# A change to a kernel

A Trainium2 kernel in Tile for eight cores. Each change is traced through the code before it is run; then its result is given, and at the end why.

## The inputs

From the reference program:

~~~python
D_MODEL = 1024
BATCH = 1
SEQ = 512
DEPTH = 1
CHUNK = 64
POOL_WINDOWS = (2, 4, 8, 16)
POOL_GROUPS = len(POOL_WINDOWS)
D_POOL = D_MODEL // 2
POOL_GC = D_POOL // POOL_GROUPS
RWKV_HEAD = 64
D_RWKV = D_MODEL
RWKV_HEADS = D_RWKV // RWKV_HEAD
D_DECAY_LORA = 64
D_AAA_LORA = 64
D_GATE_LORA = 160
D_FF = 4 * D_MODEL
N_BRANCH = 2
D_SHIFTED = 3 * D_RWKV + D_DECAY_LORA + D_AAA_LORA + D_GATE_LORA
D_IN = D_POOL + D_SHIFTED + N_BRANCH * D_MODEL
SHIFT_SPLITS = (D_RWKV, 2 * D_RWKV, 3 * D_RWKV, 3 * D_RWKV + D_DECAY_LORA,
                3 * D_RWKV + D_DECAY_LORA + D_AAA_LORA)
ALPHA = (2 * DEPTH) ** 0.25
BETA = (8 * DEPTH) ** -0.25
LN_EPS = 1e-5
GN_EPS = 64e-5
kernel_name = "hybrid_pool_rwkv7_adaln_deepnorm"
_drawn_inputs = setup_float32
def setup_float32(seed: int = 0) -> dict:
    key = jax.random.key(0)
    ks = jax.random.split(key, 28)
    L = DEPTH
    def nrm(k, shape, scale):
        return jax.random.normal(k, shape, jnp.float32) * scale
    return {
        "x": nrm(ks[0], (BATCH, SEQ, D_MODEL), 1.0),
        "c": nrm(ks[1], (BATCH, D_MODEL), 1.0),
        "w_ada": nrm(ks[2], (L, D_MODEL, 6 * D_MODEL), 0.5 * D_MODEL ** -0.5),
        "b_ada": nrm(ks[3], (L, 6 * D_MODEL), 0.02),
        "w_in": nrm(ks[4], (L, D_MODEL, D_IN), D_MODEL ** -0.5),
        "mu_shift": jax.random.uniform(ks[5], (L, D_SHIFTED), jnp.float32),
        "pool_mix": nrm(ks[6], (L, POOL_GROUPS, POOL_GC, POOL_GC), POOL_GC ** -0.5),
        "pool_scale": 1.0 + nrm(ks[7], (L, D_POOL), 0.1),
        "w_pool_up": nrm(ks[8], (L, D_POOL, D_MODEL), D_POOL ** -0.5),
        "w0": jax.random.uniform(ks[9], (L, D_RWKV), jnp.float32, -4.0, 1.0),
        "w_decay_up": nrm(ks[10], (L, D_DECAY_LORA, D_RWKV), 0.5 * D_DECAY_LORA ** -0.5),
        "a0": nrm(ks[11], (L, D_RWKV), 0.5),
        "w_aaa_up": nrm(ks[12], (L, D_AAA_LORA, D_RWKV), 0.5 * D_AAA_LORA ** -0.5),
        "w_gate_up": nrm(ks[13], (L, D_GATE_LORA, D_RWKV), D_GATE_LORA ** -0.5),
        "k_k": 0.85 + nrm(ks[14], (L, D_RWKV), 0.05),
        "k_a": 1.0 + nrm(ks[15], (L, D_RWKV), 0.05),
        "r_k": nrm(ks[16], (L, RWKV_HEADS, RWKV_HEAD), 0.1),
        "gn_g": 1.0 + nrm(ks[17], (L, D_RWKV), 0.05),
        "gn_b": nrm(ks[18], (L, D_RWKV), 0.02),
        "w_rwkv_up": nrm(ks[19], (L, D_RWKV, D_MODEL), D_RWKV ** -0.5),
        "w_out": nrm(ks[20], (L, D_MODEL, D_MODEL), BETA * D_MODEL ** -0.5),
        "ln1_g": 1.0 + nrm(ks[21], (L, D_MODEL), 0.05),
        "ln1_b": nrm(ks[22], (L, D_MODEL), 0.02),
        "w_ff1": nrm(ks[23], (L, D_MODEL, D_FF), D_MODEL ** -0.5),
        "w_ff2": nrm(ks[24], (L, D_FF, D_MODEL), BETA * D_FF ** -0.5),
        "ln2_g": 1.0 + nrm(ks[25], (L, D_MODEL), 0.05),
        "ln2_b": nrm(ks[26], (L, D_MODEL), 0.02),
    }
def setup_float32(seed=0):
    import zlib
    import numpy as np
    out = dict(_drawn_inputs(seed))
    spreads = {}
    factors = {'w_decay_up': 5.059,
     'k_k': 8.0,
     'k_a': 5.424,
     'gn_g': 7.825,
     'gn_b': 28.394,
     'ln1_b': 2.713,
     'ln2_b': 2.806,
     'pool_scale': 3.348}
    for name, (base, spread) in spreads.items():
        noise = np.random.default_rng([zlib.crc32(name.encode()), seed]).standard_normal(out[name].shape)
        drawn = base * np.exp(spread * noise) if base else spread * noise
        out[name] = __import__('jax').numpy.asarray(drawn.astype(out[name].dtype))
    for name, factor in factors.items():
        out[name] = (out[name] * factor).astype(out[name].dtype)
    return out
def setup_inputs():
    return {k: jnp.asarray(v).astype(jnp.bfloat16) for k, v in setup_float32(0).items()}
~~~

## The kernel

This version passes the check below. Parts that the changes do not touch are left out, as marked.

~~~python
import math
import numpy as np
import concourse.bass as bass
import concourse.tile as tile
from concourse import mybir
AF = mybir.ActivationFunctionType
ALU = mybir.AluOpType
BF = mybir.dt.bfloat16
F32 = mybir.dt.float32
AX = ("core_a", "core_b", "hbm")
GROUPS = [list(range(8))]
ALPHA = 2.0 ** 0.25
LN_EPS = 1e-5
GN_EPS = 64e-5
E05 = math.exp(-0.5)
# ... lines 16 to 25 left out
def _consts():
    i = np.arange(128)
    same_head = (i[:, None] // 64) == (i[None, :] // 64)
    ident = np.eye(128)
    ones_h = same_head.astype(np.float64)
# ... lines 31 to 46 left out
    return ident, np.concatenate(cols, axis=1)
class _Ordered:
    def __init__(self, tc, eng):
        self.tc, self.eng, self.on, self.last = tc, eng, False, None
    def __getattr__(self, name):
        f = getattr(self.eng, name)
        def call(*a, **k):
            r = f(*a, **k)
            if self.on and hasattr(r, "ins"):
                if self.last is not None:
                    self.tc.add_manual_dep(r.ins, self.last.ins.name, mybir.DependencyInfo(mybir.DependencyClass.NoSync, mybir.DependencyReason.DATA), reason="issue order")
# ... lines 58 to 60 left out
def kernel(tc, ins, outs):
# ... lines 62 to 66 left out
    t_cb = nc.inline_tensor(cb_np.astype(bf16), name="c_cb")
# ... lines 68 to 75 left out
    SY = nc.sync
    V, S_, T_, P_ = (_Ordered(tc, e) for e in (nc.vector, nc.scalar, nc.tensor, nc.gpsimd))
# ... lines 78 to 81 left out
    with tc.sbuf_pool(name="keep", bufs=1) as keep, tc.psum_pool(name="ps", bufs=1) as pp:
        cnt = [0]
        stack = ExitStack()
        cur = [stack.enter_context(tc.sbuf_pool(name="phase_a", bufs=1))]
        def sb(shape, dt=BF, tag=None, bufs=1):
            cnt[0] += 1
            if tag:
                return cur[0].tile(shape, dt, name=f"t{cnt[0]}", tag=tag, bufs=bufs)
            return cur[0].tile(shape, dt, name=f"t{cnt[0]}")
        def kp(shape, dt=BF):
            cnt[0] += 1
            return keep.tile(shape, dt, name=f"k{cnt[0]}")
        def ps(shape, dt=F32):
            cnt[0] += 1
            return pp.tile(shape, dt, name=f"p{cnt[0]}", tag="ps", bufs=8)
        def const(val):
            t = kp([128, 1], F32)
# ... lines 99 to 104 stand in the diff
                    tc.add_manual_dep(d.ins, g.ins.name, mybir.DependencyInfo(mybir.DependencyClass.Sync, mybir.DependencyReason.DATA), reason="load order")
            return d
        cT = sb([128, 1])
        SY.dma_start(out=cT[:], in_=ins["c"][0].rearrange("(p o) -> p o", o=1))
        wada = sb([128, 2048], tag="wa")
# ... lines 110 to 135 stand in the diff
        invc_ = sb([128, 257], F32)
        invc = invc_[:, 0:256].rearrange("p (a b) -> p a b", a=4)
        hm = invc_[:, 256:257]
        wkvr = sb([128, 3, 8, 128], tag="wp1")
        wk, wv, wr = (wkvr[:, i] for i in range(3))
        wda = sb([128, 128])
        NCB = 512 + 8 * 64 + 128
        cb = kp([128, NCB])
        g2b = kp([128, 2, 512])
        wg = sb([128, 2, 128])
        wgt = sb([128, 2, 8, 128])
        wpool = sb([128, 8, 512])
        pmix = sb([128, 4, 128])
        wada2 = [sb([128, 2048]), sb([128, 2048])]
        wru = kp([128, 8, 1024])
        wout = kp([128, 8, 1024])
        wf1 = kp([128, 8, 512])
        wf2 = kp([128, 4, 1024])
        SY.dma_start(out=invc_[:], in_=t_inv[bass.ds(pid_s, 1), :].to_broadcast([128, 257]))
        def loads1(gate):
            def ld(**kw):
                return after(SY.dma_start(**kw), gate)
            ld(out=wlo[:, 4:8, 0:288], in_=lo_src[:, 4:8])
            ld(out=wk, in_=dcols(512 + 1024))
        def loads1b(gate):
            def ld(**kw):
                return after(SY.dma_start(**kw), gate)
            ld(out=wda[0:64, :], in_=ins["w_decay_up"][0])
            ld(out=wda[64:128, :], in_=ins["w_aaa_up"][0])
            ld(out=cb[:, 0:128], in_=t_cb[:, 0:128])
        def loads2(gate):
            hist = [None, None, None]
            def ld(**kw):
                d = after(SY.dma_start(**kw), gate, hist[-3])
                hist.append(d)
            def small(**kw):
# ... lines 172 to 179 stand in the diff
                small(out=prow2[row:row + 8, :], in_=v1(nm, 8))
            for row, nm in ((8, "gn_g"), (9, "gn_b")):
                small(out=prow2[row:row + 1, :], in_=v1(nm, 1))
# ... lines 183 to 190 stand in the diff
            return hist, ld
        comb = cb[:, 1024:1152]
        ones_h, cen, j64, onesm = (cb[:, i * 128:(i + 1) * 128] for i in range(4))
        mD, mDT, mE1T, mE2T, mUP, mUPI, mID, mUPN = (cb[:, 512 + i * 64:512 + (i + 1) * 64] for i in range(8))
        bc8 = lambda m: m.unsqueeze(1).to_broadcast([128, 8, 64])
        c05 = const(0.5)
        c_one = const(1.0)
        c_lneps = const(LN_EPS)
        c_gneps = const(GN_EPS)
        c_nb = const(1e-28 * 2.0 ** 30)
        c_15 = const(15.0 * math.log(2.0))
        def gather(dst, src, pattern, rearr=False):
            with tc.collective(replica_groups=GROUPS, shared_outs=[dst], sems=1) as cc:
                (r,) = cc.sems
                if rearr:
                    inc = cc.remote_dma_broadcast_einops(dst, src, remote_sem=r, rearrange=pattern)
                else:
                    inc = cc.remote_dma_broadcast_einops(dst, src, remote_sem=r, repeat=pattern)
                cc.wait_inc(r, inc, acquire=[dst])
        S_.preload_act_table_set("sigmoid_and_others")
# ... lines 211 to 216 stand in the diff
            p = ps([128, 512])
            for j in range(n):
                g = T_.matmul(p[:, j:j + 1], lhsT=wcol(j), rhs=cond[:], start=True, stop=True)
# ... lines 220 to 224 left out
            gather(allp[:], part[:], "R p f -> S p R f")
            return allp
        def modsum(allp, n):
            tot = sb([128, n], F32)
            V.tensor_reduce(out=tot[:], in_=allp[:].rearrange("p r j -> p j r"), axis=mybir.AxisListType.X, op=ALU.add)
            return tot
        mod1a = modpart(lambda j: wada[:, j * 128:(j + 1) * 128], 16)
        P_.memset(wlo[:, :, 288:384], 0.0)
        pxoh = [ps([128, 5, 64], BF), ps([128, 3, 64], BF)]
        BY_ACT = (3, 6, 7)
        BY_DVE = (0, 1, 2, 4, 5)
        pxo = lambda b: pxoh[1][:, BY_ACT.index(b), :] if b in BY_ACT else pxoh[0][:, BY_DVE.index(b), :]
        pxh = ps([128, 8, 16], BF)
        for b in range(8):
# ... lines 239 to 251 stand in the diff
        oka = sb([128, 1], F32)
        mod1 = modsum(mod1a, 16)
        sc1 = sb([128, 8], F32)
        V.scalar_tensor_tensor(out=sc1[:], in0=mod1[:, 8:16], scalar=1.0, in1=bada(1), op0=ALU.add, op1=ALU.add)
        sh1 = sb([128, 8], F32)
        V.tensor_tensor(out=sh1[:], in0=mod1[:, 0:8], in1=bada(0), op=ALU.add)
# ... lines 258 to 261 left out
        hTh = [sb([128, 8, 4, 64]) for i in range(2)]
        def own(b, act):
            if act:
                return S_.activation(hmod[:, b, :], pxo(b), AF.Identity, bias=sh1[:, b:b + 1], scale=sc1[:, b:b + 1])
            else:
# ... lines 267 to 275 stand in the diff
        cc = front.__enter__()
        incs = [cc.remote_dma_broadcast_einops(hTh[i][:].rearrange("p r k t -> p r (k t)"), hmod[:, i * 4:i * 4 + 4, :].rearrange("p k t -> p (k t)"),
                                               remote_sem=cc.sems[i], repeat="R p f -> S p R f") for i in range(2)]
        cc.wait_inc(cc.sems[0], incs[0], acquire=[hTh[0][:]])
# ... lines 280 to 285 stand in the diff
        def xo_evac():
            S_.activation(xo[:, 0:3], pxoh[0][:, 0:3], AF.Copy, scale=ALPHA)
            S_.activation(xo[:, 4:6], pxoh[0][:, 3:5], AF.Copy, scale=ALPHA)
            S_.activation(xo[:, 3:4], pxoh[1][:, 0:1], AF.Copy, scale=ALPHA)
            S_.activation(xo[:, 6:8], pxoh[1][:, 1:3], AF.Copy, scale=ALPHA)
        pwarm = ps([128, 512])
        for _ in range(6):
            T_.matmul(pwarm[:, 0:256], lhsT=ident[:], rhs=hmod[:, 0:4, :], start=True, stop=True)
        pl = [ps([128, 80]) for _ in range(3)]
# ... lines 295 to 319 stand in the diff
        P_.memset(smask[:, :, 0:1], 0.0)
        def proj(w, hf, ks=range(8), p=None):
            p = p or ps([128, 256])
            for k in ks:
                T_.matmul(p[:], lhsT=w[:, k, :], rhs=hTh[k // 4][:, hf * 4:hf * 4 + 4, k % 4, :], start=k == 0, stop=k == 7)
            return p
        flp = lambda t: t.rearrange("p a b -> p (a b)")
        fl = lambda t: t[:].rearrange("p a b -> p (a b)")
        half = lambda dt=BF, tag=None: sb([128, 4, 64], dt, tag=tag)
        hsl = lambda hf: slice(hf * 256, hf * 256 + 256)
        VEC = lambda n, dt=BF, tag=None: [[half(dt, tag and f"{tag}{i}{f}") for f in HF] for i in range(n)]
        tA, tB = sb([128, 513], F32), sb([128, 513], F32)
        for t in (tA, tB):
            P_.memset(t[:, 0:1], 0.0)
        def shift_s(p, t, i, hf):
            S_.activation(t[:, 1 + 256 * hf:257 + 256 * hf], p[:], AF.Copy, scale=col(i))
        def shift_v(p, t, i, hf, o):
            V.scalar_tensor_tensor(out=fl(o), in0=p[:], scalar=omu[:, i:i + 1], in1=t[:, hsl(hf)], op0=ALU.mult, op1=ALU.add)
        ksq, kk, km, rinv, rim = VEC(5, tag="sv")
        k0, v0, r0, sa, k2, E3, kkn, at, bn, bt, kt, rt, bp, kq, dP = VEC(15)
        sgz, L = VEC(2, F32)
# ... lines 341 to 377 stand in the diff
                    p = ps([128, 256])
                    for i in range(4):
# ... lines 380 to 405 stand in the diff
            elif n == 1:
                V.tensor_tensor(out=fl(kkn[hf]), in0=fl(kk[hf]), in1=fl(rim[hf]), op=ALU.mult)
            elif n == 2:
                V.tensor_tensor(out=fl(bn[hf]), in0=fl(kkn[hf]), in1=fl(sa[hf]), op=ALU.mult)
            elif n == 3:
# ... lines 411 to 417 stand in the diff
            ppo = ps([128, 4, 80])
            for g in range(4):
                for k in range(8):
                    T_.matmul(ppo[:, g, :], lhsT=wpool[:, k, g * 128:(g + 1) * 128], rhs=hown[:, k, :], start=k == 0, stop=k == 7)
                if g == 3:
                    S_.copy(u[:], ppo[:])
                yield
        filler = fill_gen()
        def fill(n=1):
            for _ in range(n):
                next(filler, None)
        def big(w, nm):
            for h in range(4):
                ld(out=w[:, h * 2:h * 2 + 2], in_=ins[nm][0][h * 256:(h + 1) * 256].rearrange("(k p) c -> p k c", p=128))
        big(wru, "w_rwkv_up")
        big(wout, "w_out")
        for h in range(2):
            ld(out=wf1[:, h * 4:h * 4 + 4], in_=ins["w_ff1"][0][h * 512:(h + 1) * 512].rearrange("(k p) c -> p k c", p=128))
        HS = (slice(0, 64), slice(64, 128))
        def hps(dt=F32):
            return ps([128, 4, 64], dt)
        def pairs(hf, terms, dt=F32):
            p = hps(dt)
# ... lines 441 to 446 left out
        idm = lambda h, c: ident[HS[h], HS[h]]
        def evac(p, eng, rot=True):
            o = sb([128, 4, 64], tag="ev", bufs=16) if rot else half()
            if eng is S_:
                S_.copy(o[:], p[:])
# ... lines 452 to 471 left out
        def pl_(o, a, b, op=ALU.mult):
            P_.tensor_tensor(out=o[:], in0=a[:], in1=b, op=op)
        pc2 = kp([128, 64], F32)
        col2 = lambda i: pc2[:, i:i + 1]
        def params():
            ptr2 = ps([128, 128], BF)
            T_.transpose(ptr2[:], prow2[:], ident[:])
            S_.copy(pc2[:], ptr2[:, 0:64])
        gs = sb([128, 512])
        gg = sb([128, 512])
# ... lines 482 to 484 left out
        rk = [half(), half()]
        D2, D2T, D4, D4T, W1, U0, QT, vt, akT, att, akv, btt, ktt, rbT, rkT = ([None, None] for _ in range(15))
        def gate(f):
            pg = ps([128, 256])
            T_.matmul(pg[:], lhsT=wg[:, 0, :], rhs=loa12[:, f * 4:f * 4 + 4, 0, :], start=True, stop=False)
            T_.matmul(pg[:], lhsT=wg[0:32, 1, :], rhs=loa12[0:32, f * 4:f * 4 + 4, 1, :], start=False, stop=True)
            S_.copy(gs[:, hsl(f)], pg[:])
        part2 = sb([128, 32], F32)
        allp2 = sb([128, 8, 32], F32)
        def mod_part2():
            p = ps([128, 32])
            for j in range(32):
                T_.matmul(p[:, j:j + 1], lhsT=wada2[j // 16][:, j % 16 * 128:(j % 16 + 1) * 128], rhs=cond[:], start=True, stop=True)
                if j % 16 == 15:
                    if j == 31:
                        S_.copy(part2[:], p[:])
                    yield
        mp2 = mod_part2()
        def rmask(f):
# ... lines 504 to 506 left out
            pl_(rkT[f], t, bc4(mUPI))
        def qt(f):
            QT[f] = evac(pairs(f, [(idm, tm(rt[f])), (tm(W1[f]), tm(rbT[f]))]), S_, False)
        def bonus(f):
            pb = ps([128, 256])
            T_.matmul(pb[:], lhsT=rkm[:], rhs=fl(rk[f]), start=True, stop=True)
            V.tensor_tensor(out=fl(bv[f]), in0=pb[:], in1=fl(v0[f]), op=ALU.mult)
        def bias(f):
            V.scalar_tensor_tensor(out=fl(bb[f]), in0=fl(bv[f]), scalar=col2(9), in1=gs[:, hsl(f)], op0=ALU.add, op1=ALU.mult)
        def windows():
            s2 = sb([128, 4, 80], F32)
            P_.tensor_tensor(out=s2[:, :, 1:80], in0=u[:, :, 1:80], in1=u[:, :, 0:79], op=ALU.add)
            s4 = sb([128, 4, 80], F32)
            P_.tensor_tensor(out=s4[:, 1:4, 3:80], in0=s2[:, 1:4, 3:80], in1=s2[:, 1:4, 1:78], op=ALU.add)
            s8 = sb([128, 4, 80], F32)
            P_.tensor_tensor(out=s8[:, 2:4, 7:80], in0=s4[:, 2:4, 7:80], in1=s4[:, 2:4, 3:76], op=ALU.add)
            s16 = sb([128, 4, 80], F32)
            P_.tensor_tensor(out=s16[:, 3, 15:80], in0=s8[:, 3, 15:80], in1=s8[:, 3, 7:72], op=ALU.add)
            ms = sb([128, 4, 64], F32)
            for g, t in enumerate((s2, s4, s8, s16)):
                P_.tensor_tensor(out=ms[:, g, :], in0=t[:, g, 16:80], in1=invc[:, g, :], op=ALU.mult)
            mm = sb([128, 4, 64])
            P_.tensor_tensor(out=mm[:], in0=ms[:], in1=u[:, :, 16:80], op=ALU.subtract)
            return mm
        P_.on = True
        wpu = [sb([128, 2, 1024], tag="wp0"), sb([128, 2, 1024], tag="wa")]
        for h in range(2):
            after(P_.dma_start(out=wpu[h][:], in_=ins["w_pool_up"][0][h * 256:(h + 1) * 256].rearrange("(k p) c -> p k c", p=128)), g_e1)
        p1 = pairs(0, [(tm(bt[0]), tm(at[0]))])
# ... lines 536 to 554 stand in the diff
            S_.activation(PTn[:, hf * 4:hf * 4 + 4, :], E1[hf][:, :, 64:65], AF.Copy, scale=-1.0)
        for f in HF:
            pl_(FT[f], DT[f], bc4(mID), ALU.add)
        for f in HF:
            pl_(E1T[f], abS_[f], bc4(mE1T))
        for f in HF:
            pl_(kt[f], k2[f], E3[f][:])
        for f in HF:
            pl_(bp[f], bt[f], PTn[:, f * 4:f * 4 + 4, :].to_broadcast([128, 4, 64]))
        for f in HF:
# ... lines 565 to 579 stand in the diff
            pC = pairs(f, [(idm, tm(FT[f])), (tm(D2[f]), tm(FT[f]))])
# ... lines 581 to 606 stand in the diff
        def cols(t, a):
            return lambda h, c: t[HS[h], c, :].rearrange("p (q b s) -> p q b s", q=2, b=2)[:, :, a, :]
        c4 = lambda t, a: t[:].rearrange("p c (q b s) -> p (c q) b s", q=2, b=2)[:, :, a, :]
        c4p = lambda t: t[:].rearrange("p c (q s) -> p (c q) s", q=2)
        def pairs32(hf, terms):
            p = ps([128, 4, 32])
# ... lines 613 to 616 left out
            return p
        for f in HF:
            pA = pairs32(f, [(tm(E1T[f]), cols(Nn[f], 0))])
# ... lines 620 to 626 stand in the diff
            pA = pairs32(f, [(tm(NT[f]), cols(X1[f], 0))])
            pB = pairs32(f, [(idm, cols(NT[f], 1)), (tm(X1[f]), cols(NT[f], 1))])
            V.tensor_tensor(out=c4(Nn[f], 0), in0=c4p(pA), in1=c4(Nn[f], 0), op=ALU.add)
# ... lines 630 to 636 stand in the diff
        for f in HF:
            pA = pairs32(f, [(tm(E2T[f]), lambda h, c, f=f: Nn[f][HS[h], c, 0:32])])
            V.tensor_copy(X2[f][:, :, 0:32], pA[:])
        for f in HF:
            P_.tensor_tensor(out=dP[f][:], in0=bc4(mID), in1=PTb[f], op=ALU.mult)
# ... lines 642 to 644 left out
        for f in HF:
            pA = pairs32(f, [(tm(X2[f]), lambda h, c, f=f: NT[f][HS[h], c, 32:64])])
            V.tensor_tensor(out=NT[f][:, :, 32:64], in0=pA[:], in1=NT[f][:, :, 32:64], op=ALU.add)
        next(mp2)
# ... lines 649 to 657 stand in the diff
            pA = pairs(f, [(tm(MT[f]), tm(att[f]))])
            pB = pairs(f, [(tm(MT[f]), tm(akv[f]))])
# ... lines 660 to 665 stand in the diff
        Hs = []
        def gh(f):
            pA = pairs(f, [(tm(W1[f]), tm(btt[f]))])
            vadd(Gm[f], pA, dP[f][:])
            p = pairs(f, [(tm(btt[f]), tm(U0[f])), (tm(ktt[f]), tm(vt[f]))])
            Hs.append(half(F32))
            if f == 0:
                S_.copy(Sst[:, 1, :], p[:, 0, :])
            S_.copy(Hs[f][:], p[:])
        def gn_gen(lo, hi):
            n, f = (hi - lo), lo // 4
            q = slice(lo % 4, lo % 4 + n)
            osq, rst, y1, y2 = (sb([128, 4, 64], tag=f"gn{i}")[:, 0:n, :] for i in range(4))
            gsl = gg[:].rearrange("p (c t) -> p c t", t=64)[:, lo:hi, :]
            S_.square(osq, po[f][:, q, :])
            pvar = hps()[:, 0:n, :]
            T_.matmul(flp(pvar), lhsT=j64, rhs=flp(osq), start=True, stop=True)
            yield
            lnv = sb([128, 256], F32, tag="sh", bufs=3)[:, 0:n * 64]
            S_.activation(lnv, flp(pvar), AF.Ln, bias=c_gneps[:])
            S_.activation(flp(rst), lnv, AF.Exp, scale=-0.5)
            yield
            V.tensor_tensor(out=y1, in0=rst, in1=gsl, op=ALU.mult)
            V.tensor_tensor(out=y2, in0=po[f][:, q, :], in1=y1, op=ALU.mult)
            V.tensor_tensor(out=of[:, lo:hi, :], in0=y2, in1=bb[f][:, q, :], op=ALU.add)
            yield
        nx = lambda g: next(g, None)
        def step(c):
            e = c - 1
            if e:
                V.tensor_tensor(out=Sst[:, c, :], in0=pch[e % 2][:, e // 2, :], in1=Hs[e // 4][:, e % 4, :], op=ALU.add)
# ... lines 697 to 699 left out
        def out1(c):
            f, q = c // 4, c % 4
            for h in range(2):
                o = po[f][HS[h], q, :]
                T_.matmul(o, lhsT=U0[f][HS[h], q, :], rhs=rbT[f][HS[h], q, :], start=True, stop=False)
                T_.matmul(o, lhsT=vt[f][HS[h], q, :], rhs=rkT[f][HS[h], q, :], start=False, stop=c == 0)
# ... lines 706 to 710 left out
        mid = tc.collective(replica_groups=GROUPS, shared_outs=[allp2[:], gal[:], oa[:]], sems=3)
        mc = mid.__enter__()
        pinc = mc.remote_dma_broadcast_einops(allp2[:], part2[:], remote_sem=mc.sems[2], repeat="R p f -> S p R f")
        gh(1)
# ... lines 715 to 766 stand in the diff
        mc.wait_inc(mc.sems[2], pinc, acquire=[allp2[:]])
        mod2 = modsum(allp2, 32)
        mb2 = kp([128, 32], F32)
        V.tensor_tensor(out=mb2[:], in0=mod2[:], in1=pcb[:, 16:48], op=ALU.add)
        g1p = kp([128, 32], F32)
        V.tensor_scalar(out=g1p[:], in0=mb2[:], scalar1=1.0, scalar2=None, op0=ALU.add)
        oinc = mc.remote_dma_broadcast_einops(oa[:], of[:], remote_sem=mc.sems[1], rearrange="R p S f -> S p R f")
        mc.wait_inc(mc.sems[0], ginc, acquire=[gal[:]])
        mc.wait_inc(mc.sems[1], oinc, acquire=[oa[:]])
        mid.__exit__(None, None, None)
        mp = sb([128, 4, 64])
        for g in range(4):
            S_.activation(mp[:, g, :], pmx[:, g, :], AF.Copy, scale=col2(13 + g))
        gt1 = g1p[:, 0:8]
        sh2 = mb2[:, 8:16]
        sc2 = g1p[:, 16:24]
        gt2 = g1p[:, 24:32]
        A2 = kp([128, 8], F32)
        V.tensor_tensor(out=A2[:], in0=pc2[:, 17:25], in1=sc2, op=ALU.mult)
        B2 = kp([128, 8], F32)
        V.tensor_tensor(out=B2[:], in0=pc2[:, 25:33], in1=sc2, op=ALU.mult)
        B2b = kp([128, 8])
        V.tensor_tensor(out=B2b[:], in0=B2[:], in1=sh2, op=ALU.add)
        ag1 = kp([128, 16], F32)
        V.tensor_scalar(out=ag1[:], in0=pc2[:, 17:33], scalar1=ALPHA, scalar2=None, op0=ALU.mult)
        pyp = ps([128, 8, 64])
        for b in range(8):
            for g in range(4):
                T_.matmul(pyp[:, b, :], lhsT=wpu[g // 2][:, g % 2, b * 128:(b + 1) * 128], rhs=mp[:, g, :], start=g == 0, stop=g == 3)
        pb1 = ps([128, 4])
# ... lines 797 to 810 stand in the diff
            for k in range(lo, hi):
                V.tensor_scalar(out=wf1[:, k, :], in0=wf1[:, k, :], scalar1=A2[:, k:k + 1], scalar2=None, op0=ALU.mult)
        scale1(0, 3)
        yp = kp([128, 8, 64])
        V.tensor_tensor(out=yp[:], in0=pyp[:], in1=sg[:, :, 0, :], op=ALU.mult)
        def warm(n, rhs):
            pw = ps([128, 512])
            for _ in range(n):
                T_.matmul(pw[:], lhsT=ident[:], rhs=rhs, start=True, stop=True)
        stack.close()
        stack = ExitStack()
        cur[0] = stack.enter_context(tc.sbuf_pool(name="phase_b", bufs=1, reuse_waits="tile"))
        hl = lambda: [sb([128, 4, 64]) for _ in HF]
        b4 = lambda i: slice(i * 4, i * 4 + 4)
        pyr = [hps(), hps()]
        yr, mi = hl(), hl()
        for i in HF:
            for b in range(4):
                for r in range(8):
                    T_.matmul(pyr[i][:, b, :], lhsT=wru[:, r, (i * 4 + b) * 128:(i * 4 + b + 1) * 128], rhs=oa[:, r, :], start=r == 0, stop=r == 7)
            g_yr = V.tensor_tensor(out=yr[i][:], in0=pyr[i][:], in1=sg[:, b4(i), 1, :], op=ALU.mult)
            V.tensor_tensor(out=mi[i][:], in0=yr[i][:], in1=yp[:, b4(i), :], op=ALU.add)
        for h in range(2):
            after(SY.dma_start(out=wf2[:, h * 2:h * 2 + 2], in_=ins["w_ff2"][0][h * 256:(h + 1) * 256].rearrange("(k p) c -> p k c", p=128)), g_yr)
        for i_, nm in ((0, "ln2_g"), (1, "ln2_b")):
            for h in range(2):
                after(SY.dma_start(out=g2b[h * 64:h * 64 + 64, i_, :], in_=ins[nm][:, h * 512:h * 512 + 512].to_broadcast([64, 512])), g_yr)
        scale1(3, 6)
        pmo = [hps(), hps()]
# ... lines 840 to 842 left out
        pm, pq = ps([128, 64]), ps([128, 64])
# ... lines 844 to 859 left out
        V.tensor_tensor(out=m2[:], in0=pm[:], in1=mu[:], op=ALU.mult)
        var = sb([128, 64], F32)
        V.tensor_tensor(out=var[:], in0=pq[:], in1=m2[:], op=ALU.subtract)
# ... lines 863 to 879 left out
        tail = tc.collective(replica_groups=GROUPS, shared_outs=[a[:] for a in xa + fr + [ya]], sems=9)
        tcc = tail.__enter__()
        r3 = lambda t: t[:].rearrange("p a b c -> p a (b c)")
        xinc = [tcc.remote_dma_broadcast_einops(r3(xa[j]), xn[a // 4][:, a % 4:a % 4 + b - a, :].rearrange("p k t -> p (k t)"),
                                                remote_sem=tcc.sems[j], repeat="R p f -> S p R f") for j, (a, b) in enumerate(xp)]
        for j in range(3):
            tcc.wait_inc(tcc.sems[j], xinc[j], acquire=[xa[j][:]])
# ... lines 887 to 912 left out
        for j, q in enumerate(pieces):
# ... lines 914 to 927 left out
            finc.append(tcc.remote_dma_broadcast_einops(r3(fr[j]), r3(fs[j]), remote_sem=tcc.sems[3 + j], rearrange="R p S f -> S p R f"))
        for j, q in enumerate(pieces):
            tcc.wait_inc(tcc.sems[3 + j], finc[j], acquire=[fr[j][:]])
# ... lines 931 to 941 left out
        V.bn_stats(out=bst[:, 1, :], in_=pt1[:])
        mv = sb([128, 2], F32)
        V.bn_aggr(out=mv[:], in_=bst[:].rearrange("p a b -> p (a b)"))
        V.scalar_tensor_tensor(out=mv[:, 1:2], in0=mv[:, 0:1], scalar=mv[:, 0:1], in1=mv[:, 1:2], op0=ALU.mult, op1=ALU.add)
        pcm = ps([128, 2])
        T_.matmul(pcm[:], lhsT=combf[:], rhs=mv[:], start=True, stop=True)
        nm = sb([128, 2], F32)
        V.tensor_scalar(out=nm[:, 0:1], in0=pcm[:, 0:1], scalar1=-1.0, scalar2=None, op0=ALU.mult)
        V.scalar_tensor_tensor(out=nm[:, 1:2], in0=nm[:, 0:1], scalar=nm[:, 0:1], in1=pcm[:, 1:2], op0=ALU.mult, op1=ALU.subtract)
# ... lines 951 to 955 left out
        V.scalar_tensor_tensor(out=yg[:, 384:512], in0=pt1[:], scalar=nm[:, 0:1], in1=g2b[:, 0, 384:512], op0=ALU.add, op1=ALU.mult)
        V.scalar_tensor_tensor(out=yg[:, 192:384], in0=pt0[:, 192:384], scalar=nm[:, 0:1], in1=g2b[:, 0, 192:384], op0=ALU.add, op1=ALU.mult)
        nmr = sb([128, 1], F32)
        V.tensor_tensor(out=nmr[:], in0=nm[:, 0:1], in1=rs2[:], op=ALU.mult)
        S_.activation(yn[:, 0:192], pt0[:, 0:192], AF.Identity, bias=nmr[:], scale=rs2[:])
        V.scalar_tensor_tensor(out=yt[:, 192:512], in0=yg[:, 192:512], scalar=rs2[:], in1=g2b[:, 1, 192:512], op0=ALU.mult, op1=ALU.add)
        V.tensor_tensor(out=yg[:, 0:192], in0=yn[:, 0:192], in1=g2b[:, 0, 0:192], op=ALU.mult)
        V.tensor_tensor(out=yt[:, 0:192], in0=yg[:, 0:192], in1=g2b[:, 1, 0:192], op=ALU.add)
        yinc = tcc.remote_dma_broadcast_einops(ya[:], yt[:], remote_sem=tcc.sems[8], repeat="R p f -> S p R f")
        tcc.wait_inc(tcc.sems[8], yinc, acquire=[ya[:]])
        tail.__exit__(None, None, None)
        ov = outs[0][0].rearrange("(r t) (h c) -> h t r c", t=64, h=2)
        SY.dma_start(out=ov[0], in_=ya[0:64])
        S_.dma_start(out=ov[1], in_=ya[64:128])
        stack.close()
~~~

## The check

Each version is built for the chip and then run in the instruction-level simulator with its race detector on. The run must end, and the outputs must be finite and agree with the reference within bounds. A version can fail by a data race, a semaphore race, a deadlock, NaN or inf, wrong values, a read of memory that it has not written, or a refusal by the build. The simulator fills memory that was never written with NaN and refuses most reads of bytes that still belong to an earlier tile. Tile gives a tile its slot at its first write; tiles of one tag take their slots in the order in which the code first writes them, while other ready work may be reordered; a deadlock over slots is found when the kernel is built.

## Change 1, to the kernel above

~~~diff
--- before.py
+++ after.py
@@ -99,6 +99,7 @@
             P_.memset(t[:], val)
             return t
         pid_s = SY.partition_id()
+        pid_a = nc.scalar.partition_id()
         def after(d, *gates):
             for g in gates:
                 if g is not None:
@@ -110,26 +111,21 @@
         S_.dma_start(out=wada[:], in_=ins["w_ada"][0][:, 0:2048])
         ident = kp([128, 128])
         S_.dma_start(out=ident[:], in_=t_ident[:, :])
-        prow = sb([128, 128])
+        prow = sb([16, 128])
         prow2 = sb([128, 128])
-        P_.memset(prow[:], 0.0)
-        P_.memset(prow2[:], 0.0)
         v1 = lambda n, k: ins[n][0].rearrange("(a c) -> a c", a=k)
         x_own = sb([64, 1024])
         SY.dma_start(out=x_own[:], in_=ins["x"][0][bass.ds(pid_s * 64, 64), :])
         x_halo = sb([16, 1024])
         SY.dma_start(out=x_halo[:], in_=ins["x"][0][bass.ds((pid_s * 64 + 496) % 512, 16), :])
-        prb = sb([48, 128])
-        P_.dma_start(out=prb[:], in_=v1("b_ada", 48))
-        P_.dma_start(out=prow[10:12, :], in_=ins["mu_shift"][0][3072:3328].rearrange("(a c) -> a c", a=2))
-        P_.dma_start(out=prow[12:13, 0:32], in_=ins["mu_shift"][0:1, 3328:3360])
+        prb = sb([51, 128])
+        P_.memset(prb[:], 0.0)
+        P_.dma_start(out=prb[48:50, :], in_=ins["mu_shift"][0][3072:3328].rearrange("(a c) -> a c", a=2))
+        P_.dma_start(out=prb[50:51, 0:32], in_=ins["mu_shift"][0:1, 3328:3360])
+        P_.dma_start(out=prb[0:48, :], in_=v1("b_ada", 48))
         win = ins["w_in"][0]
         wcols = lambda st, n: win[:, st:st + n].rearrange("(k p) c -> p k c", p=128)
         dcols = lambda st: win[:, bass.ds(pid_s * 128 + st, 128)].rearrange("(k p) c -> p k c", p=128)
-        mu3 = ins["mu_shift"][0][0:3072].rearrange("(s c) -> s c", s=3)
-        SY.dma_start(out=prow[0:3, :], in_=mu3[:, bass.ds(pid_s * 128, 128)])
-        for row, nm in ((3, "w0"), (4, "a0"), (5, "k_k"), (6, "k_a")):
-            SY.dma_start(out=prow[row:row + 1, :], in_=v1(nm, 1))
         wlo = sb([128, 8, 384], tag="wp0")
         lo_src = wcols(3584, 288)
         SY.dma_start(out=wlo[:, 0:4, 0:288], in_=lo_src[:, 0:4])
@@ -172,8 +168,10 @@
                 after(SY.dma_start(**kw), gate)
             ld(out=wgt[:, 0], in_=dcols(3872))
             ld(out=wv, in_=dcols(512 + 2048))
+            small(out=cb[:, 128:NCB], in_=t_cb[:, 128:NCB])
             ld(out=wr, in_=dcols(512))
-            small(out=cb[:, 128:NCB], in_=t_cb[:, 128:NCB])
+            small(out=wg[:, 0, :], in_=ins["w_gate_up"][0][0:128])
+            small(out=wg[0:32, 1, :], in_=ins["w_gate_up"][0][128:160])
             small(out=prow2[7:8, :], in_=ins["r_k"].rearrange("o h n -> o (h n)"))
             small(out=prow2[13:17, :], in_=v1("pool_scale", 4))
             for row, nm in ((17, "ln1_g"), (25, "ln1_b")):
@@ -183,8 +181,6 @@
             ld(out=wgt[:, 1], in_=dcols(3872 + 1024))
             for h in range(2):
                 ld(out=wpool[:, h * 4:h * 4 + 4], in_=win[h * 512:(h + 1) * 512, 0:512].rearrange("(k p) c -> p k c", p=128))
-            small(out=wg[:, 0, :], in_=ins["w_gate_up"][0][0:128])
-            small(out=wg[0:32, 1, :], in_=ins["w_gate_up"][0][128:160])
             for h in range(2):
                 ld(out=wada2[h][:], in_=ins["w_ada"][0][:, 2048 + h * 2048:4096 + h * 2048])
             ld(out=pmix[:], in_=ins["pool_mix"][0].rearrange("g c d -> c g d"))
@@ -211,6 +207,11 @@
         ordered(True)
         ch = sb([128, 1], F32)
         S_.activation(ch[:], cT[:], AF.Sigmoid)
+        P_.memset(prow[:], 0.0)
+        S_.dma_start(out=prow[0:3, :], in_=ins["mu_shift"][0][0:3072].rearrange("(s c) -> s c", s=3)[:, bass.ds(pid_a * 128, 128)])
+        for row, nm in ((3, "w0"), (4, "a0"), (5, "k_k"), (6, "k_a")):
+            S_.dma_start(out=prow[row:row + 1, :], in_=v1(nm, 1))
+        P_.memset(prow2[:], 0.0)
         cond = sb([128, 1])
         V.tensor_tensor(out=cond[:], in0=ch[:], in1=cT[:], op=ALU.mult)
         def modpart(wcol, n):
@@ -239,13 +240,12 @@
             T_.transpose(pxo(b), x_own[:, b * 128:(b + 1) * 128], ident[0:64, 0:64])
         for b in range(8):
             T_.transpose(pxh[:, b, :], x_halo[:, b * 128:(b + 1) * 128], ident[0:16, 0:16])
-        ptb = ps([128, 48], BF)
-        T_.transpose(ptb[:], prb[:], ident[0:48, 0:48])
-        pcb = kp([128, 48], F32)
+        ptb = ps([128, 52], BF)[:, 0:51]
+        T_.transpose(ptb[:], prb[:], ident[0:51, 0:51])
+        pcb = kp([128, 51], F32)
+        omul = sb([128, 3], F32)
         V.tensor_copy(pcb[:], ptb[:])
         bada = lambda s: pcb[:, 8 * s:8 * s + 8]
-        ptr = ps([128, 16], BF)
-        T_.transpose(ptr[:], prow[0:16, :], ident[0:16, 0:16])
         pc = kp([128, 16], F32)
         col = lambda i: pc[:, i:i + 1]
         omu = sb([128, 16], F32)
@@ -267,9 +267,6 @@
                 V.tensor_scalar(out=hmod[:, b, :], in0=pxo(b), scalar1=sc1[:, b:b + 1], scalar2=sh1[:, b:b + 1], op0=ALU.mult, op1=ALU.add)
         for b in range(8):
             own(b, b in BY_ACT)
-        V.tensor_copy(pc[:], ptr[:])
-        V.tensor_scalar(out=omu[:], in0=pc[:, 0:16], scalar1=-1.0, scalar2=1.0, op0=ALU.mult, op1=ALU.add)
-        V.tensor_scalar(out=oka[:], in0=col(6), scalar1=-1.0, scalar2=1.0, op0=ALU.mult, op1=ALU.add)
         loa0 = sb([128, 8, 64])
         loa12 = sb([128, 8, 2, 64])
         front = tc.collective(replica_groups=GROUPS, shared_outs=[hTh[0][:], hTh[1][:], loa0[:], loa12[:]], sems=4)
@@ -280,6 +277,7 @@
         V.tensor_tensor(out=hh[:], in0=pxh[:], in1=bc16(sc1[:]), op=ALU.mult)
         S_.copy(hown[:, :, 16:80], hmod[:])
         V.tensor_tensor(out=hh[:], in0=hh[:], in1=bc16(sh1[:]), op=ALU.add)
+        V.tensor_scalar(out=omul[:], in0=pcb[:, 48:51], scalar1=-1.0, scalar2=1.0, op0=ALU.mult, op1=ALU.add)
         g_own = V.tensor_scalar(out=hown[:, :, 0:16], in0=hh[:], scalar1=hm, scalar2=None, op0=ALU.mult)
         loads1b(g_own)
         xo = kp([128, 8, 64])
@@ -295,25 +293,29 @@
         for m in range(3):
             for k in range(8):
                 T_.matmul(pl[m][:], lhsT=wlo[:, k, m * 128:(m + 1) * 128], rhs=hown[:, k, :], start=k == 0, stop=k == 7)
+        ptr = ps([128, 16], BF)
+        T_.transpose(ptr[:], prow[:], ident[0:16, 0:16])
         lo0 = sb([128, 64])
         lo12 = sb([128, 2, 64])
         lt = sb([128, 3, 64], F32)
         lx = sb([128, 3, 64])
         for m in range(3):
-            S_.activation(lt[:, m, :], pl[m][:, 15:79], AF.Copy, scale=col(10 + m))
-            V.scalar_tensor_tensor(out=lx[:, m, :], in0=pl[m][:, 16:80], scalar=omu[:, 10 + m:11 + m], in1=lt[:, m, :], op0=ALU.mult, op1=ALU.add)
+            S_.activation(lt[:, m, :], pl[m][:, 15:79], AF.Copy, scale=pcb[:, 48 + m:49 + m])
+            V.scalar_tensor_tensor(out=lx[:, m, :], in0=pl[m][:, 16:80], scalar=omul[:, m:m + 1], in1=lt[:, m, :], op0=ALU.mult, op1=ALU.add)
             if m == 0:
                 g_lo = S_.activation(lo0[0:64, :], lx[0:64, 0, :], AF.Tanh)
                 V.tensor_copy(lo0[64:128, :], lx[64:128, 0, :])
         S_.activation(lo12[:], lx[:, 1:3, :], AF.Sigmoid)
+        V.tensor_copy(pc[:], ptr[:])
+        V.tensor_scalar(out=omu[:], in0=pc[:, 0:16], scalar1=-1.0, scalar2=1.0, op0=ALU.mult, op1=ALU.add)
+        V.tensor_scalar(out=oka[:], in0=col(6), scalar1=-1.0, scalar2=1.0, op0=ALU.mult, op1=ALU.add)
         inc = cc.remote_dma_broadcast_einops(loa0[:], lo0[:], remote_sem=cc.sems[2], repeat="R p f -> S p R f")
         cc.wait_inc(cc.sems[1], incs[1], acquire=[hTh[1][:]])
         hist, ld = loads2(g_lo)
+        cc.wait_inc(cc.sems[2], inc, acquire=[loa0[:]])
         inc2 = cc.remote_dma_broadcast_einops(loa12[:].rearrange("p r m t -> p r (m t)"), lo12[:].rearrange("p a b -> p (a b)"), remote_sem=cc.sems[3], repeat="R p f -> S p R f")
-        cc.wait_inc(cc.sems[2], inc, acquire=[loa0[:]])
         cc.wait_inc(cc.sems[3], inc2, acquire=[loa12[:]])
         front.__exit__(None, None, None)
-        xo_evac()
         HF = (0, 1)
         smask = sb([128, 4, 64], F32)
         P_.memset(smask[:], 1.0)
@@ -341,37 +343,11 @@
         E1 = [sb([128, 4, 65]) for _ in HF]
         for hf in HF:
             P_.memset(E1[hf][:, :, 0:1], 1.0)
-        pk = [proj(wk, hf, range(4)) for hf in HF]
-        for _ in range(3):
-            T_.matmul(pwarm[:, 0:256], lhsT=ident[:], rhs=hTh[0][:, 0:1, :, :], start=True, stop=True)
-        for hf in HF:
-            proj(wk, hf, range(4, 8), pk[hf])
-        pz = [ps([128, 256]) for _ in HF]
-        pa = [ps([128, 256]) for _ in HF]
-        for hf in HF:
-            T_.matmul(pz[hf][:], lhsT=wda[0:64, :], rhs=loa0[0:64, hf * 4:hf * 4 + 4], start=True, stop=True)
-            T_.matmul(pa[hf][:], lhsT=wda[64:128, :], rhs=loa0[64:128, hf * 4:hf * 4 + 4], start=True, stop=True)
-        for hf in HF:
-            shift_s(pk[hf], tA, 1, hf)
-        for hf in HF:
-            shift_v(pk[hf], tA, 1, hf, k0[hf])
-        for hf in HF:
-            S_.activation(fl(sgz[hf]), pz[hf][:], AF.Sigmoid, bias=col(3))
-            S_.activation(fl(sa[hf]), pa[hf][:], AF.Sigmoid, bias=col(4))
-        S_.preload_act_table_set("natural_log_exp_and_others")
-        pn = [ps([128, 256]) for _ in HF]
-        for hf in HF:
-            V.tensor_scalar(out=fl(kk[hf]), in0=fl(k0[hf]), scalar1=col(5), scalar2=None, op0=ALU.mult)
-            V.tensor_tensor(out=fl(ksq[hf]), in0=fl(kk[hf]), in1=fl(kk[hf]), op=ALU.mult)
-            T_.matmul(pn[hf][:], lhsT=ones_h, rhs=fl(ksq[hf]), start=True, stop=True)
-        for hf in HF:
-            V.tensor_tensor_scan(out=fl(L[hf]), data0=fl(smask), data1=fl(sgz[hf]), initial=0.0, op0=ALU.mult, op1=ALU.add)
-        for hf in HF:
-            V.tensor_scalar(out=fl(km[hf]), in0=fl(sa[hf]), scalar1=col(6), scalar2=oka[:], op0=ALU.mult, op1=ALU.add)
-            V.tensor_tensor(out=fl(k2[hf]), in0=fl(k0[hf]), in1=fl(km[hf]), op=ALU.mult)
         gsd = sb([128, 8, 2, 64])
         gal = kp([128, 8, 128])
+        sg = gal[:].rearrange("p a (s t) -> p a s t", s=2)
         u = sb([128, 4, 80], F32)
+        sigq = []
         def gates_gen():
             for s in range(2):
                 for hf in HF:
@@ -380,26 +356,23 @@
                         proj(wgt[:, s], hf, range(2 * i, 2 * i + 2), p)
                         if i < 3:
                             yield
-                    yield lambda p=p, s=s, hf=hf: S_.copy(gsd[:, hf * 4:hf * 4 + 4, s, :], p[:].rearrange("p (a b) -> p a b", b=64))
+                    def ev(p=p, s=s, hf=hf):
+                        x = sb([128, 256], F32, tag="gx", bufs=2)
+                        V.tensor_scalar(out=x[:], in0=p[:], scalar1=-80.0, scalar2=None, op0=ALU.max)
+                        sigq.append(lambda: S_.activation(x[:], x[:], AF.Exp, scale=-1.0))
+                        sigq.append(lambda: S_.activation(x[:], x[:], AF.Ln, bias=c_one[:]))
+                        sigq.append(lambda: S_.activation(gsd[:, hf * 4:hf * 4 + 4, s, :], x[:].rearrange("p (a b) -> p a b", b=64), AF.Exp, scale=-1.0))
+                    yield ev
         gates = gates_gen()
+        def sig(n=1):
+            for _ in range(n):
+                if sigq:
+                    sigq.pop(0)()
         def fill_gates(n=1):
             for _ in range(n):
                 ev = next(gates, None)
                 if ev:
                     ev()
-        for _ in range(3):
-            next(gates)
-        gev = [next(gates)]
-        for _ in range(3):
-            next(gates)
-        gev.append(next(gates))
-        for hf in HF:
-            lnn = sb([128, 256], F32, tag="sh", bufs=3)
-            S_.activation(lnn[:], pn[hf][:], AF.Ln, bias=c_nb[:], scale=2.0 ** 30)
-            S_.activation(fl(rinv[hf]), lnn[:], AF.Exp, bias=c_15[:], scale=-0.5)
-            S_.activation(fl(E3[hf]), fl(L[hf]), AF.Exp, scale=E05)
-            g_e1 = S_.activation(E1[hf][:, :, 1:65], L[hf][:], AF.Exp, scale=-E05)
-            gev[hf]()
         def prod(hf, n):
             if n == 0:
                 V.tensor_scalar(out=fl(rim[hf]), in0=fl(rinv[hf]), scalar1=1e12, scalar2=None, op0=ALU.min)
@@ -411,7 +384,49 @@
                 V.tensor_tensor(out=bt[hf][:], in0=bn[hf][:], in1=E3[hf][:], op=ALU.mult)
             else:
                 V.tensor_tensor(out=at[hf][:], in0=kkn[hf][:], in1=E1[hf][:, :, 0:64], op=ALU.mult)
-        for n in range(5):
+        pk = [proj(wk, hf, range(4)) for hf in HF]
+        pz = [ps([128, 256]) for _ in HF]
+        pa = [ps([128, 256]) for _ in HF]
+        for hf in HF:
+            T_.matmul(pz[hf][:], lhsT=wda[0:64, :], rhs=loa0[0:64, hf * 4:hf * 4 + 4], start=True, stop=True)
+        for hf in HF:
+            T_.matmul(pa[hf][:], lhsT=wda[64:128, :], rhs=loa0[64:128, hf * 4:hf * 4 + 4], start=True, stop=True)
+        for hf in HF:
+            proj(wk, hf, range(4, 8), pk[hf])
+        for hf in HF:
+            S_.activation(fl(sgz[hf]), pz[hf][:], AF.Sigmoid, bias=col(3))
+        for hf in HF:
+            S_.activation(fl(sa[hf]), pa[hf][:], AF.Sigmoid, bias=col(4))
+        for hf in HF:
+            shift_s(pk[hf], tA, 1, hf)
+        S_.preload_act_table_set("natural_log_exp_and_others")
+        pn = [ps([128, 256]) for _ in HF]
+        V.tensor_tensor_scan(out=fl(L[0]), data0=fl(smask), data1=fl(sgz[0]), initial=0.0, op0=ALU.mult, op1=ALU.add)
+        for hf in HF:
+            shift_v(pk[hf], tA, 1, hf, k0[hf])
+            V.tensor_scalar(out=fl(kk[hf]), in0=fl(k0[hf]), scalar1=col(5), scalar2=None, op0=ALU.mult)
+            V.tensor_tensor(out=fl(ksq[hf]), in0=fl(kk[hf]), in1=fl(kk[hf]), op=ALU.mult)
+        V.tensor_tensor_scan(out=fl(L[1]), data0=fl(smask), data1=fl(sgz[1]), initial=0.0, op0=ALU.mult, op1=ALU.add)
+        for _ in range(3):
+            next(gates)
+        g0 = next(gates)
+        for hf in HF:
+            T_.matmul(pn[hf][:], lhsT=ones_h, rhs=fl(ksq[hf]), start=True, stop=True)
+        for hf in HF:
+            P_.tensor_scalar(out=fl(km[hf]), in0=fl(sa[hf]), scalar1=col(6), scalar2=oka[:], op0=ALU.mult, op1=ALU.add)
+            P_.tensor_tensor(out=fl(k2[hf]), in0=fl(k0[hf]), in1=fl(km[hf]), op=ALU.mult)
+        for _ in range(3):
+            next(gates)
+        g1 = next(gates)
+        for hf in HF:
+            lnn = sb([128, 256], F32, tag="sh", bufs=3)
+            S_.activation(lnn[:], pn[hf][:], AF.Ln, bias=c_nb[:], scale=2.0 ** 30)
+            S_.activation(fl(rinv[hf]), lnn[:], AF.Exp, bias=c_15[:], scale=-0.5)
+            g_e1 = S_.activation(E1[hf][:, :, 1:65], L[hf][:], AF.Exp, scale=-E05)
+            S_.activation(fl(E3[hf]), fl(L[hf]), AF.Exp, scale=E05)
+        pv = [proj(wv, 0)]
+        g0()
+        for n in (0, 1, 4, 2, 3):
             prod(0, n)
         bc4 = lambda m: m.unsqueeze(1).to_broadcast([128, 4, 64])
         def fill_gen():
@@ -536,19 +551,20 @@
         p2 = pairs(0, [(tm(at[0]), tm(bt[0]))])
         prod(1, 0)
         prod(1, 1)
+        prod(1, 4)
         vmask(DT[0], p1, mDT)
         prod(1, 2)
+        prod(1, 3)
         vmask(D[0], p2, mD)
-        prod(1, 3)
-        prod(1, 4)
+        shift_s(pv[0], tB, 2, 0)
         abS_ = [evac(p1, S_)]
-        pv = [proj(wv, 0)]
-        shift_s(pv[0], tB, 2, 0)
+        pv.append(proj(wv, 1))
         p1 = pairs(1, [(tm(bt[1]), tm(at[1]))])
         p2 = pairs(1, [(tm(at[1]), tm(bt[1]))])
         vmask(DT[1], p1, mDT)
         abS_.append(evac(p1, S_))
         vmask(D[1], p2, mD)
+        g1()
         PTb = [E1[f][:, :, 64:65].to_broadcast([128, 4, 64]) for f in HF]
         PTn = sb([128, 8, 1])
         for hf in HF:
@@ -565,15 +581,17 @@
             pl_(E2T[f], abS_[f], bc4(mE2T))
         for f in HF:
             pl_(kq[f], kt[f], PTb[f])
-        pv.append(proj(wv, 1))
         shift_s(pv[1], tB, 2, 1)
+        shift_v(pv[0], tB, 2, 0, v0[0])
+        pr = [proj(wr, 0)]
         for f in HF:
             pA = pairs(f, [(tm(DT[f]), tm(D[f]))])
             pB = pairs(f, [(tm(D[f]), tm(DT[f]))])
             D2[f] = evac(pA, V)
             D2T[f] = evac(pB, S_)
-        shift_v(pv[0], tB, 2, 0, v0[0])
-        pr = [proj(wr, 0)]
+        shift_v(pv[1], tB, 2, 1, v0[1])
+        shift_s(pr[0], tA, 0, 0)
+        pr.append(proj(wr, 1))
         for f in HF:
             pA = pairs(f, [(tm(D2T[f]), tm(D2[f]))])
             pB = pairs(f, [(tm(D2[f]), tm(D2T[f]))])
@@ -581,26 +599,28 @@
             D4[f] = evac(pA, V)
             D4T[f] = evac(pB, S_)
             S_.copy(P2[f][:], pC[:])
-        shift_v(pv[1], tB, 2, 1, v0[1])
-        shift_s(pr[0], tA, 0, 0)
-        pr.append(proj(wr, 1))
+        shift_v(pr[0], tA, 0, 0, r0[0])
+        shift_s(pr[1], tA, 0, 1)
+        params()
+        fill_gates(4)
         for f in HF:
             pA = pairs(f, [(tm(D4T[f]), tm(D4[f]))])
             pB = pairs(f, [(idm, tm(P2[f])), (tm(D4[f]), tm(P2[f]))])
             vadd(ID8[f], pA, bc4(mID))
             S_.copy(P4[f][:], pB[:])
-        shift_v(pr[0], tA, 0, 0, r0[0])
-        shift_s(pr[1], tA, 0, 1)
-        params()
-        fill_gates(2)
+        shift_v(pr[1], tA, 0, 1, r0[1])
+        sig(1)
+        fill_gates(4)
         for f in HF:
             pA = pairs(f, [(tm(P4[f]), tm(ID8[f]))])
             pB = pairs(f, [(tm(ID8[f]), tm(P4[f]))])
             V.tensor_copy(Nn[f][:], pA[:])
             S_.copy(NT[f][:], pB[:])
-        shift_v(pr[1], tA, 0, 1, r0[1])
+        sig(1)
         for f in HF:
             pl_(rt[f], r0[f], E1[f][:, :, 1:65])
+        for f in HF:
+            pl_(rk[f], r0[f], k2[f][:])
         P_.tensor_scalar(out=rkm[:], in0=ones_h, scalar1=col2(7), scalar2=None, op0=ALU.mult)
         akp = [pairs(f, [(tm(kt[f]), tm(at[f]))]) for f in HF]
         vtp = [pairs(f, [(tm(v0[f]), lambda h, c: cen[HS[h], HS[h]])]) for f in HF]
@@ -620,7 +640,7 @@
             V.tensor_copy(c4(X1[f], 0), c4p(pA))
             vt[f] = evac(vtp[f], S_, False)
         akT[0] = vmask(half(), akp[0], mUP)
-        fill_gates(1)
+        sig(1)
         for f in HF:
             btt[f] = evac(trans(f, bp[f]), S_, False)
         for f in HF:
@@ -630,7 +650,7 @@
             S_.copy(c4(NT[f], 1), c4p(pB))
         akT[1] = vmask(half(), akp[1], mUP)
         fill(1)
-        fill_gates(1)
+        sig(1)
         for f in HF:
             att[f] = evac(trans(f, at[f]), V, False)
         rmask(0)
@@ -649,9 +669,14 @@
         rmask(1)
         for f in HF:
             ktt[f] = evac(trans(f, kq[f]), S_, False)
-        for f in HF:
-            pl_(rk[f], r0[f], k2[f][:])
+        sig(2)
         MT = NT
+        gate(0)
+        gate(1)
+        V.tensor_scalar(out=gg[:], in0=gs[:], scalar1=col2(8), scalar2=None, op0=ALU.mult)
+        for f in HF:
+            bonus(f)
+        sig(1)
         next(mp2)
         fill(1)
         for f in HF:
@@ -660,6 +685,9 @@
             W1[f] = evac(pA, V, False)
             U0[f] = evac(pB, S_, False)
         fill(1)
+        for f in HF:
+            bias(f)
+        sig(2)
         of = kp([128, 8, 64])
         oa = kp([128, 8, 64])
         Sst = sb([128, 8, 64])
@@ -715,52 +743,53 @@
         po = [hps(), hps()]
         pch = [ps([128, 4, 64]) for _ in range(2)]
         gn = [gn_gen(0, 4), gn_gen(4, 6), gn_gen(6, 8)]
-        fill_gates(1)
         step(1)
+        sig(12)
         qt(0)
-        fill_gates(1)
+        ginc = mc.remote_dma_broadcast_einops(gal[:], gsd[:].rearrange("p a s t -> p a (s t)"), remote_sem=mc.sems[0], rearrange="R p S f -> S p R f")
         mm = windows()
+        mc.wait_inc(mc.sems[2], pinc, acquire=[allp2[:]])
+        mc.wait_inc(mc.sems[0], ginc, acquire=[gal[:]])
         step(2)
-        gate(0)
-        fill_gates(1)
-        gate(1)
-        fill_gates(1)
+        out1(0)
         step(3)
-        out1(0)
         out1(1)
         out2(1)
         qt(1)
-        V.tensor_scalar(out=gg[:], in0=gs[:], scalar1=col2(8), scalar2=None, op0=ALU.mult)
-        ginc = mc.remote_dma_broadcast_einops(gal[:], gsd[:].rearrange("p a s t -> p a (s t)"), remote_sem=mc.sems[0], rearrange="R p S f -> S p R f")
         step(4)
         out1(2)
         out2(2)
         out1(3)
         out2(3)
-        bonus(0)
         nx(gn[0])
         step(5)
         out1(4)
         out2(4)
-        bonus(1)
         step(6)
-        bias(0)
         out1(5)
         out2(5)
         nx(gn[0])
-        nx(gn[1])
         out1(6)
         step(7)
+        nx(gn[1])
         out2(6)
         out1(7)
         out2(7)
         nx(gn[2])
         nx(gn[1])
         nx(gn[0])
-        bias(1)
         nx(gn[2])
         nx(gn[1])
         nx(gn[2])
+        oinc = mc.remote_dma_broadcast_einops(oa[:], of[:], remote_sem=mc.sems[1], rearrange="R p S f -> S p R f")
+        xo_evac()
+        mod2 = modsum(allp2, 32)
+        mb2 = kp([128, 32], F32)
+        V.tensor_tensor(out=mb2[:], in0=mod2[:], in1=pcb[:, 16:48], op=ALU.add)
+        g1p = kp([128, 32], F32)
+        V.tensor_scalar(out=g1p[:], in0=mb2[:], scalar1=1.0, scalar2=None, op0=ALU.add)
+        mc.wait_inc(mc.sems[1], oinc, acquire=[oa[:]])
+        mid.__exit__(None, None, None)
         pmx = hps()
         for g in range(4):
             T_.matmul(pmx[:, g, :], lhsT=pmix[:, g, :], rhs=mm[:, g, :], start=True, stop=True)
@@ -797,14 +826,6 @@
         for m in range(4):
             for k in range(8):
                 T_.matmul(pb1[:, m:m + 1], lhsT=wf1[:, k, m * 128:(m + 1) * 128], rhs=B2b[:, k:k + 1], start=k == 0, stop=k == 7)
-        sg = kp([128, 8, 2, 64])
-        ga = sb([128, 8, 128], F32, tag="wp1")
-        for i in HF:
-            a, o, d = (t[:, i * 4:i * 4 + 4].rearrange("p a f -> p (a f)") for t in (ga, sg[:].rearrange("p a s t -> p a (s t)"), gal))
-            V.tensor_scalar(out=a, in0=d, scalar1=-80.0, scalar2=None, op0=ALU.max)
-            S_.activation(a, a, AF.Exp, scale=-1.0)
-            S_.activation(a, a, AF.Ln, bias=c_one[:])
-            S_.activation(o, a, AF.Exp, scale=-1.0)
         b1 = kp([128, 4], F32)
         V.tensor_copy(b1[:], pb1[:])
         def scale1(lo, hi):
~~~

### Trace

1. Hunks in order.
- `pid_a = nc.scalar.partition_id()` is added.
- `prow` becomes [16,128], and its memset and loads move to after `ch`, with the loads on `S_`. `prow2`'s memset moves too.
- `prb` becomes [51,128] with the three mu rows at 48:51. `wg` and `cb` loads are reordered.
- `ptb` has 52 columns sliced to 51, `pcb` is [128,51], and `omul` is new. `ptr`, `pc`, `omu` and `oka` move behind the `pl` matmuls.
- The wait on `sems[2]` moves ahead of `inc2`. `xo_evac()` leaves the front section.
- `sg` becomes a view of `gal`. The gate evacuation becomes `ev`, with tag "gx", `bufs=2`, and three activations queued in `sigq`, popped by `sig`.
- k, z, a, v and r projections and the products are reordered. `km` and `k2` go to `P_`.
- `fill_gates` and `sig` calls are placed through the chunk solve. `gate`, `bonus` and `bias` move earlier.
- The mid section sends `ginc` early. It gains its own waits, `oinc`, `xo_evac`, `mod2`, `g1p` and `mid.__exit__`.
- The old sigmoid block (`ga`, old `sg`) is removed.

2. `prow` and `prb`. `P_.memset(prow[:], 0.0)` precedes the row DMAs 0:3 and 3..6, so all 16 rows have writers before `T_.transpose(ptr[:], prow[:], ident[0:16, 0:16])`. `P_.memset(prb[:], 0.0)` covers row 50 beyond column 32, and the other 50 rows come by DMA. `prow2`'s memset still precedes `loads2`, which fills it. Tile orders each memset and DMA pair as writes to one tile.

3. Does a 51-column bf16 transpose spill? The Trainium skill (PSUM) states that a 2-byte transpose writes pairs, and that an odd count zeroes the half-word after it. `ps([128, 52], BF)[:, 0:51]` leaves that half-word inside the tile. Closed.

4. `pcb[:, 48 + m:49 + m]` is F32, one value per partition, and written by `V.tensor_copy(pcb[:], ptb[:])`. `omul` is written from `pcb[:, 48:51]` before `lx` reads it. `pc`, `omu` and `oka` are now written after `lo12`; their readers `col(3)`, `omu[:, i:i + 1]` and `oka[:]` follow in the code. Closed.

5. `P_.tensor_scalar(out=fl(km[hf]), in0=fl(sa[hf]), scalar1=col(6), scalar2=oka[:], ...)` and the `k2` product touch SBUF only, so the GpSimd ban on PSUM is respected.

6. PSUM occupancy. `xo_evac()` now runs near the end, so `pxoh` pins two of eight banks. `pk`, `pz` and `pa` take six more, which makes eight exactly. The next writes, for the gate projection and `pn`, wait for `pz` and `pa` to be read by `S_.activation(fl(sgz[hf]), ...)` and `S_.activation(fl(sa[hf]), ...)`, which need no later TensorE work. Late in the section, `po` 2, `pch` 2, `pxoh` 2 and one `pvar` tile make at most seven. Tight, but no cycle is seen there.

7. The new tag "gx". Each `ev` runs `x = sb([128, 256], F32, tag="gx", bufs=2)` and a `V.tensor_scalar` that is the first write of `x`. The three accessors on ScalarE are only appended to `sigq`. Count them by hand:
- `g0()` writes x0, and `sigq` holds 3. Slot 1 of 2 is taken.
- `g1()` writes x1, and `sigq` holds 6. Slot 2 of 2 is taken.
- `params()`, then `fill_gates(4)`: four `next` calls finish the s=1, hf=0 group (three plain yields, then `ev`). This calls `ev` for x2. No `sig` has been called by then.

8. Does x2 find a slot? It needs x0's last accessor, the third queued activation, `S_.activation(gsd[...], x[:]..., AF.Exp, scale=-1.0)`. Pops follow the code:
- First `sig(1)`, after the `P4` copies: Exp of x0.
- Second `sig(1)`, after `S_.copy(NT[f][:], pB[:])`: Ln of x0.
- Third `sig(1)`, after the `vt` evacuations and the `akT[0]` mask: the last Exp of x0.

So x0 is released only at the third `sig(1)`.

9. Can later work proceed while x2 waits? `_Ordered.call` adds a dependency from every instruction on an engine to the previous one (`self.tc.add_manual_dep(r.ins, self.last.ins.name, ...)`, reason "issue order"). `ordered(True)` stands before `ch`; its body is left out, but the name and the wrapper indicate that it switches `on` for VectorE and ScalarE, with `P_.on = True` set apart later. On VectorE, the x2 write therefore precedes `vadd(ID8[f], pA, bc4(mID))`.

10. Follow the cycle.
- x2's write on VectorE waits for the third ScalarE pop, to free x0.
- That pop stands behind `S_.copy(NT[f][:], pB[:])` on ScalarE.
- That copy reads `pB = pairs(f, [(tm(ID8[f]), tm(P4[f]))])`, which reads `ID8`.
- `ID8` is written on VectorE behind x2's write.

This closes a cycle. Even without the ScalarE chain for `NT`, the third pop comes after the `vt` evacuations. x3, from the second `fill_gates(4)`, has the same shape with x1, whose last activation is the sixth pop. The finding rests on the issue chain being on.

11. Mid section. The added lines wait on `sems[2]` with `pinc`, on `sems[0]` with `ginc`, send `oinc`, wait on `sems[1]`, and call `mid.__exit__`. Is the old block removed? The hunk covers old lines 715 to 766 and ends at the `pmx` matmul. The next hunk begins at old 797, new 826. The first hunk ends with an offset of 29 (743+53 against 715+52), and 826−797 is 29 too. So old lines 767 to 796 stay.

12. Those kept lines start with `mc.wait_inc(mc.sems[2], pinc, acquire=[allp2[:]])` and go on to a second `oinc` send, second waits on `sems[0]` and `sems[1]`, and a second `mid.__exit__(None, None, None)`. Only one broadcast ever raises `sems[2]`, and only one raises `sems[0]`. If `wait_inc` asks for a further `pinc`, it is never met. A builder check against using a closed collective is equally conceivable; what `wait_inc` does there is not printed, so this is a second fault of uncertain kind.

13. Remaining places. `sg` as a view of `gal` has `gsd` sigmoid values as its source: `sig(12)` precedes `ginc`, so all twelve queued activations are issued before the send. The earlier pops total 9, and the rest are drained there. `bias` follows `gate`, `bonus` and `params()`. These close.

14. Weighing. The "gx" slot cycle follows from printed program order, with x2 needing x0 while x0's readers sit behind work that depends on x2's successors. It would be found when the kernel is built. The leftover mid block points to a wait with no matching increment, or to a refusal. Forecast: the version does not pass, and it deadlocks.

Verdict before the run: it deadlocks (chance of passing: 3 in 100).

### Result

The version deadlocked.

~~~text
concourse.bass_interp.DeadlockException: Deadlock detected!
Tile t202_774 (needed by I-775, InstTensorScalarPtr from kernel.py::54) is waiting for a slot of tag 'gx' of pool 'phase_a' (bufs=2); all of that tag's slots are held by t130_475, t178_597.
If the tiles on a line above must be live at the same time, raise bufs= for their tag or give some of them another tag.
Core 0, ins I-802, InstTensorTensor from kernel.py::54 deadlocked waiting for instruction I-775, InstTensorScalarPtr from kernel.py::54 to start in instruction I-802
Core 0, ins I-830, InstTensorTensor from kernel.py::54 deadlocked waiting for instruction I-802, InstTensorTensor from kernel.py::54 to start in instruction I-830
Core 0, ins I-848, InstMatmult from kernel.py::54 deadlocked waiting for instruct
~~~

## Trying a fix

Steps 7, 8 and 10 found this: t130_475 and t178_597 are x0 and x1, t202_774 is x2, written by I-775; I-802 and I-830 are likely the `ID8` adds. The third line breaks off. Pops must precede x2's and x3's writes; step 12's surviving second block must go.

~~~diff
--- before.py
+++ after.py
@@ -603,4 +603,5 @@
         shift_s(pr[1], tA, 0, 1)
         params()
+        sig(3)
         fill_gates(4)
         for f in HF:
@@ -610,5 +611,5 @@
             S_.copy(P4[f][:], pB[:])
         shift_v(pr[1], tA, 0, 1, r0[1])
-        sig(1)
+        sig(3)
         fill_gates(4)
         for f in HF:
@@ -794,14 +795,4 @@
         for g in range(4):
             T_.matmul(pmx[:, g, :], lhsT=pmix[:, g, :], rhs=mm[:, g, :], start=True, stop=True)
-        mc.wait_inc(mc.sems[2], pinc, acquire=[allp2[:]])
-        mod2 = modsum(allp2, 32)
-        mb2 = kp([128, 32], F32)
-        V.tensor_tensor(out=mb2[:], in0=mod2[:], in1=pcb[:, 16:48], op=ALU.add)
-        g1p = kp([128, 32], F32)
-        V.tensor_scalar(out=g1p[:], in0=mb2[:], scalar1=1.0, scalar2=None, op0=ALU.add)
-        oinc = mc.remote_dma_broadcast_einops(oa[:], of[:], remote_sem=mc.sems[1], rearrange="R p S f -> S p R f")
-        mc.wait_inc(mc.sems[0], ginc, acquire=[gal[:]])
-        mc.wait_inc(mc.sems[1], oinc, acquire=[oa[:]])
-        mid.__exit__(None, None, None)
         mp = sb([128, 4, 64])
         for g in range(4):
~~~

Three pops release x0 before x2, and three more release x1 before x3; their inputs come from `g0()` and `g1()`, so no later work holds them. The remaining six entries drain before `ginc`, at no cost in SBUF. Removing the repeated block leaves one announcement per send. The risk is PSUM: `pxoh` keeps two of eight banks until `xo_evac()`, and left-out lines may take more. Passing is somewhat more likely than not. Chance of passing: 70 in 100.

The patched version passed the check.

The run confirms that the patched version passes; it was not run on a chip. The patch cures the slot fault. It gives up part of the spreading of the activations: the later `sig(2)` after `bias` and `sig(12)` find nothing left. "Pops must precede x2's and x3's writes" is stricter than the rule: with `bufs=2` the pops that free a slot may also come later in the code, as long as they do not stand behind work that needs the waiting write. With `bufs=4` no slot would be reused, if SBUF has room. Deleting the second mid block was not tested alone.

## Why change 1 failed

The rule, from the message and the wrapper's "issue order" dependency: a tile's readers must not be issued behind work that depends on the write waiting for that tile's slot. The starting kernel had no `gx` tag: it copied `p` straight into `gsd`.

The leftover block breaks a second rule: each `wait_inc` announces a count, and the kernel's end waits for every announced count, so each needs a send. `pinc` and `ginc` were each announced twice and sent once.

On a chip. The build stops while the instructions are being ordered, so no program exists and nothing reaches a chip.

The trace in hindsight. Steps 7, 8 and 10 decided it. Recounted: four `next` calls per gate group, twelve queued activations, nine pops before `sig(12)` in the failing version, and the offset of 29 all hold. Step 9 rested on the left-out body of `ordered`; the message, in which I-802 waits for I-775 to start, settles that the issue chain is on for VectorE, while its printed lines end before they show ScalarE's. Step 12's second fault, the leftover mid block, is in the failing version and is deleted in the patched one. Its own effect was not run, since the slot deadlock came first; by the rule for announced counts it would leave a wait that is never met, unless the second `mid.__exit__` were refused earlier.

To carry over. When a change queues a rotating tile's readers to be issued later, count for each new first write whether all readers of the tile whose slot it reuses are already issued and, if not, whether they stand behind work that needs that write on an ordered engine.
